# A change to a kernel

A Trainium2 kernel in raw Bass. Each change is traced through the code before it is run; then its result is given, and at the end why.

## The inputs

From the reference program:

~~~python
D_MODEL = 1024
BATCH = 1
SEQ = 256
DEPTH = 2
HEAD_DIM = 64
ATTN_SCALE = HEAD_DIM ** -0.5
ROPE_THETA = 10000.0
Q_BLOCK = 128
NEG_INF = -1e30
NORM_EPS = 1e-6
A_HEADS = D_MODEL // (4 * HEAD_DIM)
A_KV_HEADS = max(1, A_HEADS // 2)
A_WINDOW = 128
B_HEADS = D_MODEL // (4 * HEAD_DIM)
B_KV_HEADS = 1
CMP_STRIDE = 16
CMP_LEN = 2 * CMP_STRIDE
CMP_HIDDEN = 4 * HEAD_DIM
SLC_LEN = 64
SLC_TOPK = 16
NSA_WINDOW = 512
SLC_FORCED_SCORE = 1e9
C_HEAD_DIM = 128
C_HEADS = D_MODEL // (2 * C_HEAD_DIM)
CONV_WIDTH = 4
GDN_CHUNK = 64
D_FF_RAW = -(-8 * D_MODEL // 3)
D_FF = -(-D_FF_RAW // 256) * 256
A_Q = A_HEADS * HEAD_DIM
A_KV = A_KV_HEADS * HEAD_DIM
B_Q = B_HEADS * HEAD_DIM
B_KV = B_KV_HEADS * HEAD_DIM
B_GATES = 3 * B_HEADS
C_QK = C_HEADS * C_HEAD_DIM
MIX_WIDTH = A_Q + B_Q + C_QK
IN_SPLITS = (A_Q, A_KV, A_KV, B_Q, B_KV, B_KV, B_KV, B_KV, B_KV, B_KV, B_GATES, 3 * C_QK, C_QK, C_HEADS, C_HEADS)
IN_WIDTH = sum(IN_SPLITS)
N_HEADS = 16
A_HEADS_2 = 8
def setup_inputs(seed=0):
    out = dict(first_inputs(seed))
    for name, value in second_inputs(seed + 1).items():
        if name != "x":
            out[name + "_2"] = value
    return out
def setup_inputs(seed=0):
    import zlib
    import numpy as np
    out = dict(_drawn_inputs(seed))
    spreads = {}
    factors = {'attn_sinks': 5.828,
     'cmp_pe_k': 8.0,
     'cmp_pe_v': 3.861,
     'idx_k_norm_2': 3.211,
     'ffn_norm_2': 2.752,
     'conv_b_2': 2.769,
     'final_norm_2': 2.835}
    for name, (base, spread) in spreads.items():
        noise = np.random.default_rng([zlib.crc32(name.encode()), seed]).standard_normal(out[name].shape)
        drawn = base * np.exp(spread * noise) if base else spread * noise
        out[name] = jnp.asarray(drawn.astype(out[name].dtype))
    for name, factor in factors.items():
        out[name] = (out[name] * factor).astype(out[name].dtype)
    return out
~~~

## The kernel

This version passes the check below. Parts that the changes do not touch are left out, as marked.

~~~python
import concourse.bass as bass
from concourse import mybir
from contextlib import ExitStack
F32 = mybir.dt.float32
F32R = mybir.dt.float32r
ALU = mybir.AluOpType
ACT = mybir.ActivationFunctionType
AX = mybir.AxisListType
P = 128
S = 256
QT = S // P
D = 1024
# ... lines 13 to 27 left out
NEG = -1e30
N_CMP = S // 16 - 1
CMP_PAIRS = 16
GH = 4
GD = 128
NCH = QT * GH
# ... lines 34 to 47 left out
CN = dict(cos=(0, 256), sin=(256, 256), ident=(512, 128), rot=(640, 128), ones=(768, 128), halves=(896, 128),
          upper=(1024, 128), strict=(1152, 128), levels=(1280, 896), causal0=(2176, 128), band1=(2304, 256),
          causal1=(2560, 256), cmp_mask=(2816, 30), cmp_valid=(2846, 30), final1=(2876, 8), final2=(2884, 8),
# ... lines 51 to 63 left out
def hybrid_then_mixture(nc, xT, c, vec1, vec2, consts, dist, table, ada, w_mix, w_tok, w_cmp, w_out, w_gu, w_dn,
# ... lines 65 to 127 left out
    with ctx:
# ... lines 129 to 137 left out
        arena = sb("arena", [P, 23104])
# ... lines 139 to 152 left out
        pT = sb("pT", [P, 2, QT, NG * P])
# ... lines 154 to 174 left out
        def view(at, *shape):
            size = 1
            for n in shape:
                size *= n
            flat = arena[:, at:at + size]
            if len(shape) == 1:
                return flat
            if len(shape) == 2:
                return flat.rearrange("p (a b) -> p a b", a=shape[0])
            return flat.rearrange("p (a b c) -> p a b c", a=shape[0], b=shape[1])
        conv_in = view(0, 12, S + 3)
        conv = view(3108, 12, S)
        kn = view(0, NCH, GD)
        kb = view(1024, NCH, GD)
        vb = view(2048, NCH, GD)
        qn = view(3072, NCH, GD)
        kbg = view(4096, GH, GD)
        qd = view(4608, GH, GD)
        kd = view(5120, GH, GD)
        act_T = view(0, FT, S)
        cv = view(FT * S, 2, 2, S)
        tok = view(6656, 3, NCH, GD)
        kbqT = view(6656, NCH, 2, GD)
        knT = view(8704, NCH, GD)
        qdT = view(0, GH, GD)
        Dm = view(10240, NCH, P)
        MT = view(21056, NCH, P)
        QKT = view(1024, NCH, P)
        MbT = view(13312, 2, NCH, P)
        X = view(15360, NCH, P)
# ... lines 205 to 212 stand in the diff
        sq_tok = view(17408, NCH, GD)
        o_n = view(15360, NCH, GD)
        raw = view(21056, 8, S)
        dist_sb = view(21056, 2, BIAS_W)[0:33]
        tab_rows = view(21824, 2, BIAS_W)[0:16]
        rot = view(14336, 7, S)
        xpe = view(16384, 2, CMP_PAIRS * N_CMP).rearrange("p a (k n) -> p a k n", k=CMP_PAIRS)
        tmp = sg
        acc = view(18432, 2, CH)
        late_sums = view(18432, CH)
        ada_late = view(19008, KT, CH)
        qk2 = view(0, 25, S)
        vv2 = view(12800, QT, 1024)
        bias2 = view(14912, 2, 16, S)
        wi = view(6400, QT, 16)
        max8 = view(6432, 8)
        rel = mix[:, :, :].rearrange("p (a s) n -> p a s n", a=2)
        score, work, selm = h[:, 0:2, :], h[:, 2:4, :], h[:, 4:6, :]
        bank = ctx.enter_context(nc.psum_tensor("bank", [P, 8, 512], F32))
        def vec(l, name):
            at, n = V1[name]
            return v1[:, l, at:at + n]
        def vec_b(l, name):
            at, n = V2[name]
            return v2[:, l, at:at + n]
        def const(name):
            at, n = CN[name]
            return cn[:, at:at + n]
        ident = const("ident")
        upper = const("upper")
# ... lines 243 to 255 left out
        acc_ready = sem("acc_ready")
# ... lines 257 to 306 left out
        state_ready = sem("state_ready")
        state_copied = sem("state_copied")
# ... lines 309 to 331 left out
        dve_chain = sem("dve_chain")
# ... lines 333 to 340 left out
        def hybrid_units(l):
            us = []
            for qt in range(QT):
                qs, w = slice(qt * P, qt * P + P), P * (qt + 1)
                rows = [(0, LO), (1, LO), (0, HI), (1, HI)]
                us.append(dict(
                    q=[rot[r, t, qs] for t, r in rows], k=[rot[r, 2, 0:w] for _, r in rows], w=w,
                    bias=over(const("causal0") if qt == 0 else const("band1"), NG), sink=vec(l, "sink"),
# ... lines 349 to 352 left out
            for qt in range(QT):
                qs, w = slice(qt * P, qt * P + P), P * (qt + 1)
                causal = over(const("causal0") if qt == 0 else const("causal1"), NG)
                cm = const("cmp_mask")[:, qt * N_CMP:(qt + 1) * N_CMP]
                cval = const("cmp_valid")[:, qt * N_CMP:(qt + 1) * N_CMP]
# ... lines 358 to 373 left out
        def biased_units(q0, k0, v0, groups, bset, g0, sel):
            us = []
            for g in range(groups):
                for qt in range(QT):
# ... lines 378 to 380 left out
                    us.append(dict(
# ... lines 382 to 384 left out
                        sel=over(selm[:, qt, 0:w], NG) if sel else None,
# ... lines 386 to 477 left out
        def _(pe):
# ... lines 479 to 538 left out
            def tokens_chunk(name, nn, j):
                for part in range(2):
# ... lines 541 to 543 left out
                    for qt in range(QT):
# ... lines 545 to 548 left out
                        if part == 1 or qt == QT - 1:
                            last.then_inc(gemm_ready, 1)
            def norm_sums(n):
                for k in range(KT):
                    if k % 2 == 0:
                        pe.wait_ge(sq_ready, 4 * n + k // 2 + 1)
                    last = nc.tensor.matmul(bank[:, 7, 0:S], const("ones"), h[:, k, :],
                                            start=(k == 0), stop=(k == KT - 1))
                last.then_inc(ssq_ready, 1)
            def modulations(m0, m1):
                for m in range(m0, m1):
                    pe.wait_ge(acc_ready, m + 1)
                    for t in range(4):
                        at = MOD_COL + 4 * m + t
                        sums_m = acc[:, m % 2, :] if ada_at[m] is not None else late_sums
                        last = nc.tensor.matmul(bank[:, 7, at:at + 1], sums_m[:, t * P:t * P + P],
                                                const("ones")[:, 0:1], start=True, stop=True)
                    last.then_inc(mod_ready, 1)
            def attention(name, m_next=None):
                u0, u1 = stages[name]
                def scores(u):
                    U = units[u]
                    if u >= 2:
                        pe.wait_ge(logits_done, u - 1)
                    for s in range(NG):
                        last = nc.tensor.matmul(bank[:, 2 * (u % 2) + s // 2, (s % 2) * S:(s % 2) * S + U["w"]],
                                                U["q"][s], U["k"][s], start=True, stop=True)
                    last.then_inc(scores_ready, 1)
                def transposes(u):
                    pe.wait_ge(probs_ready, u + 1)
                    if u >= 1:
                        pe.wait_ge(pt_ready, u)
                    for kt, n in key_tiles(u):
                        for s in range(NG):
                            last = nc.tensor.transpose(bank[0:n, 4 + kt, s * P:s * P + P],
                                                       lg[:, u % DEPTH, s, kt * P:kt * P + n], ident)
                    last.then_inc(trans_ready, 1)
                def values(u):
                    U = units[u]
                    pe.wait_ge(pt_ready, u + 1)
                    if U["start"] and evacs_before(u):
                        pe.wait_ge(o_evac, evacs_before(u))
                    tiles = key_tiles(u)
                    for lo, hi, v in U["pv"]:
                        for kt, n in tiles:
                            last = nc.tensor.matmul(
                                bank[0:HD, 6, lo * P:hi * P], v(kt), pT[0:n, u % 2, kt, lo * P:hi * P],
                                start=U["start"] and kt == 0, stop=U["end"] and kt == tiles[-1][0])
                    last.then_inc(pv_done, 1)
                for u in range(u0, u0 + DEPTH):
                    scores(u)
                for u in range(u0, u1):
                    if m_next and u == u0 + 2:
                        modulations(m_next, m_next + 1)
                    transposes(u)
                    if u + DEPTH < u1:
                        scores(u + DEPTH)
                    values(u)
# ... lines 607 to 612 left out
            def token_major(l, j0, j1):
                pe.wait_ge(silu_ready, 3 * (l + 1))
                for j in range(j0, j1):
                    group(l, j, [conv[:, 4 * (j // 2) + hd, (j % 2) * P:(j % 2) * P + P] for hd in range(GH)])
            def log_decays(l):
                pe.wait_ge(g_ready, l + 1)
                pe.wait_ge(gt_copied, 13 * l + 4)
                pe.wait_ge(rope_done, 7 * (l + 1))
                nc.tensor.matmul(bank[:, 3, 0:NCH], upper, small[:, 96:96 + NCH], start=True, stop=True)
                for ch in range(NCH):
                    last = nc.tensor.matmul(bank[:, 4 + ch // 4, (ch % 4) * P:(ch % 4) * P + P], gB[:, ch, :], upper,
                                            start=True, stop=True)
                last.then_inc(gc_ready, 1)
            def delta_net(l, m_next):
                u_end = stages[f"hybrid{l}"][1]
                pe.wait_ge(logits_done, u_end)
                pe.wait_ge(pt_ready, u_end)
                pe.wait_ge(o_evac, evacs_before(u_end))
                pe.wait_ge(scaled, l + 1)
                lists = [[kb[:, 4 * cc + i, :] for i in range(4)] for cc in range(2)] \
                    + [[kn[:, 4 * cc + i, :] for i in range(4)] for cc in range(2)] \
                    + [[qn[:, 4 * cc + i, :] for i in range(4)] for cc in range(2)] + [[qd[:, i, :] for i in range(4)]]
                for j, srcs in enumerate(lists):
                    group(l, 6 + j, srcs)
                pe.wait_ge(gt_copied, 13 * (l + 1))
                for ch in range(NCH):
                    last = nc.tensor.matmul(bank[:, KQ_BANKS[ch // 2], (ch % 2) * S:(ch % 2) * S + S], knT[:, ch, :],
                                            kbqT[:, ch, :, :].rearrange("p a n -> p (a n)"), start=True, stop=True)
# ... lines 641 to 648 stand in the diff
                            pe.wait_ge(x_upd, l * 2 * LEVELS + 2 * (lv - 1) + half + 1)
                        for i in range(4):
                            ch = 4 * half + i
                            last = nc.tensor.matmul(bank[:, half, i * P:i * P + P], MbT[:, lv % 2, ch, :],
                                                    X[:, ch, :] if lv else ident, start=True, stop=True)
                        last.then_inc(t1_ready, 1)
                    for half in range(2 if lv else 0):
                        pe.wait_ge(t1_copied, l * 2 * (LEVELS - 1) + 2 * (lv - 1) + half + 1)
                        for i in range(4):
                            ch = 4 * half + i
                            if lv < LEVELS - 1:
                                nc.tensor.matmul(bank[:, 2 + half, i * P:i * P + P], XT[:, ch, :], T1[:, ch, :],
                                                 start=True, stop=True)
                            last = nc.tensor.matmul(bank[:, 4 + half, i * P:i * P + P], T1[:, ch, :], XT[:, ch, :],
                                                    start=True, stop=True)
                        last.then_inc(dx_ready, 1)
                pe.wait_ge(x_upd, (l + 1) * 2 * LEVELS)
                for ch in range(NCH):
                    nc.tensor.matmul(bank[:, ch // 4, (ch % 4) * P:(ch % 4) * P + P], XT[:, ch, :], vb[:, ch, :],
                                     start=True, stop=True)
                for i in range(GH):
                    last = nc.tensor.matmul(bank[:, 2, i * P:i * P + P], kbg[:, i, :], XT[:, GH + i, :],
                                            start=True, stop=True)
                last.then_inc(u_ready, 1)
                pe.wait_ge(u_copied, l + 1)
                for i in range(GH):
                    last = nc.tensor.matmul(bank[:, 3, i * P:i * P + P], kd[:, i, :], U[:, i, :], start=True, stop=True)
                last.then_inc(state_ready, 1)
                for i in range(GH):
                    last = nc.tensor.matmul(bank[:, 4, i * P:i * P + P], QKT[:, i, :], U[:, i, :], start=True, stop=True)
                last.then_inc(o_ready, 1)
                pe.wait_ge(state_copied, l + 1)
                for i in range(GH):
                    last = nc.tensor.matmul(bank[:, 5, i * P:i * P + P], wT[:, i, :], st[:, i, :], start=True, stop=True)
                last.then_inc(ws_ready, 1)
                pe.wait_ge(vnew_ready, l + 1)
                for i in range(GH):
                    nc.tensor.matmul(bank[:, 6, i * P:i * P + P], qdT[:, i, :], st[:, i, :], start=True, stop=False)
# ... lines 687 to 692 stand in the diff
            def projection(name, done):
                pe.wait_ge(mix_ready, done)
                for nn in range(2):
                    columns_chunk(name, nn, 4 * nn, (hi_T, mix_lo))
            def up(name, first, m_next=None):
                ph = phases[name]
                u0, t0 = ph["u0"], ph["t0"]
                def one(j, split, free):
                    for part in range(2):
                        pe.wait_ge(w_lo_ready, split + part)
                        w = split_half(u0 + 2 * j + part, CH // 2)
                        if j + part == 0:
                            pe.wait_ge(gemm_freed, free + 1)
                            first_tiles(w, (hi_T, h_lo), first)
                            continue
                        for m in range(2):
                            pe.wait_ge(gemm_freed, free + 2 * part + m)
                            channel_tile(bank[:, 2 * part + m, 0:S], w, m * P, (hi_T, h_lo)).then_inc(gemm_ready, 1)
                turns = 11 // SLOTS
                pe.wait_ge(gemm_freed, t0)
                with pe.Fori(0, turns) as i:
                    for j in range(SLOTS):
                        one(j, i * (2 * SLOTS) + u0 + 2 * j + 1, i * (4 * SLOTS) + t0 + 4 * j - 3)
                for j in range(SLOTS * turns, 11):
                    if m_next:
                        modulations(m_next + j - SLOTS * turns, m_next + j - SLOTS * turns + 1)
                    one(j, u0 + 2 * j + 1, t0 + 4 * j - 3)
            def down(name, done):
                ph = phases[name]
                for j in range(KT):
                    if name == "dn0" and j in NEXT_ADA:
# ... lines 724 to 726 left out
                        modulations(m, m + 1)
# ... lines 728 to 746 left out
            modulations(0, ADA_FIRST)
            n = 0
            for l in range(L1):
# ... lines 750 to 755 left out
                def rotate(j):
                    if 8 <= j < 14:
# ... lines 758 to 761 left out
                        nc.tensor.matmul(bank[:, 4 + t % 2, 0:S], const("rot"), raw[:, t, :], start=True, stop=True)\
                            .then_inc(rot_ready, 1)
                for nn in range(5):
                    if nn == 4:
                        modulations(m, m + 1)
                    columns_chunk(f"in{l}", nn, 4 * nn, (hi_T, h_lo), norm_end[n] - KT, rotate)
                modulations(m + 1, m + 2)
                tokens_chunk(f"in{l}", 5, 20)
                for qt in range(QT):
                    tile_free(f"tok{l}", qt)
                for part in range(2):
                    u = phases[f"tok{l}"]["u0"] + part
                    half_in(u)
                    for qt in range(QT):
                        last = token_tile(bank[:, (22 + qt) % 4, 0:TOKW], split_half(u, TOKW), 0, TOKW, (hi_T, h_lo), qt,
                                          KT // 2 * part, KT // 2)
                        if part == 1 or qt == QT - 1:
# ... lines 779 to 804 left out
                modulations(m + 2, m + 3)
# ... lines 806 to 808 left out
                attention(f"hybrid{l}", m + 3)
# ... lines 810 to 817 left out
            for l, name in enumerate(("even", "odd")):
# ... lines 819 to 827 left out
                if l == 0:
                    tile_free("tail", 0)
                    for part in range(2):
# ... lines 831 to 836 left out
                        for qt in range(QT):
                            last = token_tile(bank[:, 1 + qt, 0:16], w, P, P + 16, (hi_T, h_lo), qt, KT // 2 * part, KT // 2)
                            if part == 1 or qt == QT - 1:
                                last.then_inc(gemm_ready, 1)
                    pe.wait_ge(ki_sq, 1)
                    nc.tensor.matmul(bank[:, 7, 0:S], const("halves"), tmp[:, 0, :], start=True, stop=True)\
# ... lines 843 to 845 left out
                    for i in range(QT * 4):
# ... lines 847 to 856 left out
                    pe.wait_ge(ix_relu, QT * 4)
                else:
                    pe.wait_ge(gemm_freed, phases["o1"]["t0"])
                attention(name)
# ... lines 861 to 867 left out
        def _(act):
            ch = Chain(act, act_chain)
            def norm_squares(n):
# ... lines 871 to 883 left out
                nc.scalar.activation(std[:, :], bank[:, 7, 0:S], ACT.Sqrt, bias=const("eps"), scale=1.0 / D)\
# ... lines 885 to 913 left out
            def attention(name):
                u0, u1 = stages[name]
                def exps(u):
                    U, b = units[u], u % DEPTH
                    act.wait_ge(logits_done, u + 1)
                    for s in range(NG):
                        last = nc.scalar.activation(lg[:, b, s, 0:U["w"]], lg[:, b, s, 0:U["w"]], ACT.Exp,
                                                    bias=negm[:, b, s:s + 1], accum_out=sums[:, b, s:s + 1])
                    if U["sink"] is not None:
                        last = nc.scalar.activation(esink[:, b, :], esink[:, b, :], ACT.Exp)
                    last.then_inc(exps_done, 1)
                def copy_pt(u):
                    act.wait_ge(trans_ready, u + 1)
                    if u >= 2:
                        act.wait_ge(pv_done, u - 1)
                    for kt, m in key_tiles(u):
                        last = nc.scalar.activation(pT[0:m, u % 2, kt, :], bank[0:m, 4 + kt, :], ACT.Copy)
                    last.then_inc(pt_ready, 1)
                exps(u0)
                exps(u0 + 1)
                for u in range(u0, u1):
                    copy_pt(u)
                    if u + 2 < u1:
                        exps(u + 2)
# ... lines 938 to 941 left out
            def token_major(l, j0, j1):
                for j in range(j0, j1):
                    group(l, j, tok[:, j // 2, GH * (j % 2):GH * (j % 2) + GH, :])
# ... lines 945 to 953 left out
            def decays(l):
                act.wait_ge(g_arg, 4 * l + 3)
                nc.scalar.activation(small[:, 128:144], small[:, 128:144], ACT.Sqrt, bias=const("eps")).then_inc(g_fun, 1)
# ... lines 957 to 960 left out
            def delta_net(l):
                act.wait_ge(o_evac, evacs_before(stages[f"hybrid{l}"][1]))
                nc.scalar.activation(hi_T[:, 0:4, :], mix[:, 0:4, :], ACT.Copy).then_inc(mix_hi_ready, 1)
                for cc in range(2):
                    group(l, 6 + cc, kbqT[:, GH * cc:GH * cc + GH, 0, :])
                for cc in range(2):
                    group(l, 8 + cc, knT[:, GH * cc:GH * cc + GH, :])
                for cc in range(2):
                    group(l, 10 + cc, kbqT[:, GH * cc:GH * cc + GH, 1, :])
# ... lines 970 to 972 left out
                for lv in range(1, LEVELS):
                    for half in range(2):
                        act.wait_ge(t1_ready, l * 2 * LEVELS + 2 * lv + half + 1)
# ... lines 976 to 983 left out
                nc.scalar.activation(wT, bank[:, 2, :].rearrange("p (a n) -> p a n", a=4), ACT.Copy).then_inc(u_copied, 1)
                act.wait_ge(state_ready, l + 1)
                nc.scalar.activation(st, bank[:, 3, :].rearrange("p (a n) -> p a n", a=4), ACT.Copy)\
                    .then_inc(state_copied, 1)
                for cc in range(2):
                    act.wait_ge(o_ready, 2 * l + cc + 1)
                    for i in range(GH):
                        at = GH * cc + i
# ... lines 992 to 994 left out
                    at = slice(152 + GH * cc, 156 + GH * cc)
                    nc.scalar.activation(small[:, at], small[:, 144 + GH * cc:148 + GH * cc], ACT.Sqrt,
                                         bias=const("eps"), scale=1.0 / GD).then_inc(o_std, 1)
# ... lines 998 to 1019 left out
            for l in range(L1):
# ... lines 1021 to 1038 left out
                for qt in range(QT):
                    take(name, 20 + qt, z[:, qt, :], bank[:, qt, :], ACT.Silu)
                conv_silu(l, 2)
                for qt in range(QT):
                    take(f"tok{l}", qt, tokp[:, qt, :], bank[:, 2 + qt, 0:TOKW])
                act.wait_ge(gemm_freed, phases[f"out{l}"]["t0"])
                for qt in range(QT):
# ... lines 1046 to 1058 left out
                attention(f"hybrid{l}")
# ... lines 1060 to 1083 left out
            for l, name in enumerate(("even", "odd")):
# ... lines 1085 to 1089 left out
                for nn, kind in enumerate(phases[name]["kinds"]):
                    if kind == "tokens":
                        half = 0 if nn in (2, 4) else 1
                        high(u0 + 2 * nn + AHEAD)
                        for qt in range(QT):
# ... lines 1095 to 1104 left out
                if l == 0:
                    take("tail", 0, qk2[:, 24, :], bank[:, 0, 0:S])
                    for qt in range(QT):
# ... lines 1108 to 1113 left out
                    nc.scalar.activation(std[:, :], bank[:, 7, 0:S], ACT.Sqrt, bias=const("eps"), scale=1.0 / HD)\
                        .then_inc(ki_std, 1)
                    for i in range(QT * 4):
# ... lines 1117 to 1124 left out
                attention(name)
# ... lines 1126 to 1163 left out
        def _(dve):
# ... lines 1165 to 1169 left out
            def normalise_tile(k, scale, out, sig):
                V.scalar_tensor_tensor(out=out[:, k, :], in0=x[:, k, :], scalar=scale[:, k:k + 1], in1=rstd[:, :],
                                       op0=ALU.mult, op1=ALU.mult).then_inc(sig, 1)
# ... lines 1173 to 1176 left out
            def normalise(n, scale, shift=None, between=None):
# ... lines 1178 to 1183 left out
                for k in range(KT):
# ... lines 1185 to 1187 left out
                    else:
                        ins = V.scalar_tensor_tensor(out=h_lo[:, k, :], in0=h[:, k, :], scalar=shift[:, k:k + 1],
                                                     in1=hi_T[:, k, :].bitcast(F32), op0=ALU.add, op1=ALU.subtract)
# ... lines 1191 to 1212 left out
            def attention(name, steps=()):
                u0, u1 = stages[name]
                def logits(u):
# ... lines 1216 to 1221 left out
                    ch(V.scalar_tensor_tensor(out=out, in0=s_ps, scalar=SCALE, in1=U["bias"], op0=ALU.mult, op1=ALU.add))
                    if U.get("sel") is not None:
                        ch(V.tensor_tensor(out, out, U["sel"], ALU.add))
                    red = V.tensor_reduce(out=negm[:, b, :], in_=out, op=ALU.max, axis=AX.X, negate=True)
                    if U["sink"] is not None:
                        ch(red)
                        ch(V.scalar_tensor_tensor(out=negm[:, b, :], in0=U["sink"], scalar=-1.0, in1=negm[:, b, :],
                                                  op0=ALU.mult, op1=ALU.min))
                        red = V.tensor_tensor(esink[:, b, :], U["sink"], negm[:, b, :], ALU.add)
                    red.then_inc(logits_done, 1)
                def recip(u):
                    U, b = units[u], u % DEPTH
                    dve.wait_ge(exps_done, u + 1)
                    if U["sink"] is not None:
                        ch(V.tensor_tensor(sums[:, b, :], sums[:, b, :], esink[:, b, :], ALU.add))
                    r = V.reciprocal(rec[:, b, :], sums[:, b, :])
                    if U["gate"] is not None:
                        ch(r)
                        r = V.tensor_tensor(rec[:, b, :], rec[:, b, :], U["gate"], ALU.mult)
# ... lines 1241 to 1266 left out
            ga3 = ga.rearrange("p (c h) -> p c h", c=QT)
            def softplus(l):
                ch(V.tensor_tensor(ga3, tokp[:, :, A_COL:A_COL + 4], over(vec(l, "dt"), QT), ALU.add))
                ch(V.tensor_scalar(relu, ga, 0.0, None, ALU.max))
                ch(V.scalar_tensor_tensor(out=small[:, 80:88], in0=ga, scalar=-1.0, in1=ga, op0=ALU.mult, op1=ALU.min))
                V.tensor_copy(ga, small[:, 80:88]).then_inc(g_arg, 1)
                ch(V.tensor_copy(beta.rearrange("p (c h) -> p c h", c=QT),
                                 small[:, 0:32].rearrange("p (c n) -> p c n", c=QT)[:, :, 12:16]))
                dve.wait_ge(g_fun, 4 * l + 1)
                V.tensor_scalar(ga, ga, 1.0, None, ALU.add).then_inc(g_arg, 1)
                dve.wait_ge(g_fun, 4 * l + 2)
                ch(V.tensor_tensor(relu, relu, ga, ALU.add))
                ch(V.scalar_tensor_tensor(out=g.rearrange("p (c h) -> p c h", c=QT),
                                          in0=relu.rearrange("p (c h) -> p c h", c=QT), scalar=-1.0, in1=over(ea, QT),
                                          op0=ALU.mult, op1=ALU.mult))
                V.tensor_copy(gB, along(g, P)).then_inc(g_ready, 1)
                dve.wait_ge(gt_copied, 13 * l + 4)
                for qk in range(2):
                    ch(V.tensor_tensor(sq_tok, tok[:, qk], tok[:, qk], ALU.mult))
                    last = V.tensor_reduce(out=rqk[:, NCH * qk:NCH * qk + NCH], in_=sq_tok, op=ALU.add, axis=AX.X)
# ... lines 1287 to 1302 left out
            def operands(l):
                def step0():
                    dve.wait_ge(g_fun, 4 * l + 3)
                    ch(V.reciprocal(rqk, rqk))
                    ch(V.tensor_scalar(rqk[:, 0:NCH], rqk[:, 0:NCH], GD ** -0.5, None, ALU.mult))
                    dve.wait_ge(gt_copied, 13 * l + 6)
                    ch(V.tensor_tensor(qn, tok[:, 0], along(rqk[:, 0:NCH], GD), ALU.mult))
                def step1():
                    ch(V.tensor_tensor(kn, tok[:, 1], along(rqk[:, NCH:2 * NCH], GD), ALU.mult))
                def step2():
                    ch(V.tensor_tensor(vb, tok[:, 2], along(beta, GD), ALU.mult))
                def step3():
                    ch(V.tensor_tensor(kb, kn, along(beta, GD), ALU.mult))
                def step4():
                    dve.wait_ge(g_fun, 4 * l + 4)
                    ch(V.tensor_tensor(Dm, Dm, over(upper, NCH), ALU.mult))
                def step5():
                    ch(V.tensor_tensor(kbg, kb[:, GH:NCH], along(eg[:, GH:NCH], GD), ALU.mult))
                    ch(V.tensor_tensor(kd, kn[:, 0:GH], along(ekd[:, 0:GH], GD), ALU.mult))
                def step6():
                    V.tensor_tensor(qd, qn[:, GH:NCH], along(eg[:, GH:NCH], GD), ALU.mult).then_inc(scaled, 1)
                    dve.wait_ge(scaled, l + 1)
                return [step0, step1, step2, step3, step4, step5, step6]
            def delta_net(l, m_next):
                mix_low(3 * l + 1, slice(0, 4), slice(0, S))
                weigh(m_next)
                for b in range(4):
                    dve.wait_ge(kq_ready, 4 * l + b + 1)
                    ps = bank[:, KQ_BANKS[b], :].rearrange("p (i a n) -> p i a n", i=2, a=2)
                    ch.mark(V.tensor_tensor(MT[:, 2 * b:2 * b + 2], ps[:, :, 0, :], Dm[:, 2 * b:2 * b + 2], ALU.mult))
# ... lines 1333 to 1339 stand in the diff
                        if lv == 0:
                            dve.wait_ge(mb_ready, l * LEVELS + 1)
                            dve.wait_ge(t1_ready, l * 2 * LEVELS + half + 1)
                            ps = bank[:, half, :].rearrange("p (a n) -> p a n", a=4)
                            V.tensor_tensor(X[:, hs], over(ident, 4), ps, ALU.subtract)
                            V.tensor_tensor(XT[:, hs], over(ident, 4), MbT[:, 0, hs], ALU.subtract).then_inc(x_upd, 1)
                        else:
                            dve.wait_ge(dx_ready, l * 2 * (LEVELS - 1) + 2 * (lv - 1) + half + 1)
                            if lv < LEVELS - 1:
                                ps = bank[:, 2 + half, :].rearrange("p (a n) -> p a n", a=4)
# ... lines 1350 to 1355 stand in the diff
                    .then_inc(vnew_ready, 1)
                dve.wait_ge(z_scaled, l + 1)
                for cc in range(2):
                    dve.wait_ge(o_std, 2 * l + cc + 1)
                    at = slice(152 + GH * cc, 156 + GH * cc)
                    ch(V.reciprocal(small[:, at], small[:, at]))
                    for i in range(GH):
                        last = V.scalar_tensor_tensor(
                            out=o_n[:, GH * cc + i, :], in0=bank[:, 4 + 2 * cc, i * P:i * P + P],
                            scalar=small[:, 152 + GH * cc + i:153 + GH * cc + i],
                            in1=z[:, cc, i * GD:i * GD + GD], op0=ALU.mult, op1=ALU.mult)
                    last.then_inc(on_ready, 1)
                for cc in range(2):
                    cs = slice(cc * P, cc * P + P)
                    dve.wait_ge(mix_hi_ready, 3 * l + cc + 2)
                    V.tensor_tensor(mix_lo[:, 4:8, cs], bank[:, (13 + cc) % 4, :].rearrange("p (a n) -> p a n", a=4),
                                    hi_T[:, 4:8, cs].bitcast(F32), ALU.subtract).then_inc(mix_ready, 1)
            def residual(name, gate):
                ph = phases[name]
                each = 2 if ph["kinds"][0] == "down" else 1
                for k in range(KT):
                    if name == "dn0" and k in NEXT_ADA[:-1]:
                        weigh(ADA_L + 1 + NEXT_ADA.index(k))
                    if name == "dn0" and k == KT - 1:
# ... lines 1380 to 1385 left out
                    if gate is None:
                        ins = V.tensor_tensor(x[:, k, :], x[:, k, :], ps, ALU.add)
                    else:
                        ins = V.scalar_tensor_tensor(out=x[:, k, :], in0=ps, scalar=gate[:, k:k + 1], in1=x[:, k, :],
                                                     op0=ALU.mult, op1=ALU.add)
                    ins.then_inc(gemm_freed, 1)
                    used = range(ph["u0"] + 2 * k, ph["u0"] + 2 * k + 2) if each == 2 else [ph["u0"] + k // 2] * (k % 2)
                    for u in used:
                        if u < ph["u1"] - 1:
                            low(u + AHEAD)
            def weigh(m):
                at = ada_at[m]
                if at is None:
                    dve.wait_ge(late_in, 16 * (ada_alone.index(m) + 1))
                    dve.wait_ge(mod_ready, m)
                    w, out = ada_late, late_sums
                else:
                    dve.wait_ge(slot_in[at % SLOTS], 16 * (at // SLOTS + 1))
                    if m >= 2:
                        dve.wait_ge(mod_ready, m - 1)
                    w, out = ring[:, at % SLOTS, :].rearrange("p (k n) -> p k n", k=KT), acc[:, m % 2, :]
                ch(V.tensor_scalar(out, w[:, 0, :], c_silu[:, 0:1], None, ALU.mult))
                for k in range(1, KT):
                    ins = V.scalar_tensor_tensor(out=out, in0=w[:, k, :], scalar=c_silu[:, k:k + 1], in1=out,
                                                 op0=ALU.mult, op1=ALU.add)
# ... lines 1411 to 1416 stand in the diff
                                      vec(l, "ada_b")[:, 4 * m0:4 * m1], ALU.add)
                if read:
                    ins.then_inc(read, 1)
                    dve.wait_ge(read, 2 + 3 * l)
                else:
                    ch(ins)
            def norm_gain(l, part):
                return V.scalar_tensor_tensor(out=gain[:, l, part, :], in0=mod[:, l, 24 * part + 8:24 * part + 16],
                                              scalar=1.0, in1=vec(l, ("norm_mix", "norm_ffn")[part]),
                                              op0=ALU.add, op1=ALU.mult)
            V.memset(conv_in[:, :, 0:3], 0.0).then_inc(act_ready, 1)
            dve.wait_ge(act_ready, 1)
            dve.wait_ge(c_ready, 1)
            for m in range(ADA_FIRST):
                if m == 2:
                    rms(0)
                weigh(m)
            n = 0
            for l in range(L1):
                if l:
                    ch(V.memset(conv_in[:, :, 0:3], 0.0))
                if l == 0:
                    dve.wait_ge(consts_in, 16 * 3)
                    dve.wait_ge(mod_ready, ADA_FIRST)
                    modulation(0, 0, ADA_FIRST)
# ... lines 1442 to 1451 left out
                weigh(m)
                t0 = phases[f"in{l}"]["t0"]
                for t in range(6):
                    if t == 2:
                        weigh(m + 1)
                    dve.wait_ge(gemm_freed, t0 + t + 1)
                    dve.wait_ge(rot_ready, 6 * l + t + 1)
                    ch.mark(V.tensor_tensor(tmp[:, 0, :], raw[:, t, :], const("cos"), ALU.mult))
                    ch(V.tensor_tensor(tmp[:, 1, :], bank[:, 4 + t % 2, 0:S], const("sin"), ALU.mult))
                    V.tensor_tensor(rot[:, t, :], tmp[:, 0, :], tmp[:, 1, :], ALU.add).then_inc(rope_done, 1)
# ... lines 1462 to 1465 left out
                for kv, pe_name in enumerate(("pe_k", "pe_v")):
                    for two, rows in enumerate((LO, HI)):
                        base = raw[rows, 6 + kv, :].rearrange("p (n q a) -> p a q n", q=8, a=2)[:, two]
                        for hf in range(2):
                            last = V.tensor_tensor(
                                xpe[rows, kv, 8 * hf:8 * hf + 8, :], base[:, :, hf:hf + N_CMP],
                                along(vec(l, pe_name)[rows, 8 * hf:8 * hf + 8], N_CMP), ALU.add)
                    last.then_inc(xpe_ready, 1)
                cw = vec(l, "conv").rearrange("p (j t) -> p j t", j=4)
                for part in range(3):
                    dve.wait_ge(gemm_freed, t0 + 8 + 4 * part + 4)
                    for tap in range(4):
                        if tap:
                            ch.wait()
                        for t in range(4 * part, 4 * part + 4):
                            src, wt = conv_in[:, t, tap:tap + S], cw[:, tap, t:t + 1]
                            if tap == 0:
                                ins = V.tensor_scalar(conv[:, t, :], src, wt, None, ALU.mult)
                            else:
                                ins = V.scalar_tensor_tensor(out=conv[:, t, :], in0=src, scalar=wt, in1=conv[:, t, :],
                                                             op0=ALU.mult, op1=ALU.add)
# ... lines 1487 to 1491 left out
                ch(V.tensor_scalar(small[:, 0:32], small[:, 0:32], 1.0, None, ALU.add))
                ch(V.reciprocal(small[:, 0:32], small[:, 0:32]))
                softplus(l)
                weigh(m + 2)
                decays(l)
                weigh(m + 3)
                attention(f"hybrid{l}", operands(l))
# ... lines 1499 to 1506 left out
                def gate_chunk(j, turn=None):
                    step = 0 if turn is None else turn * (4 * SLOTS)
                    tiles = 0 if turn is None else turn * (2 * SLOTS)
                    for b in range(2):
# ... lines 1511 to 1514 left out
                        V.tensor_tensor(act_T[:, at, :], sg[:, b, :].rearrange("p (a n) -> p a n", a=1),
                                        bank[:, 2 * b + 1, 0:S].rearrange("p (a n) -> p a n", a=1), ALU.mult)\
# ... lines 1517 to 1521 left out
                weigh(m + 6)
# ... lines 1523 to 1525 left out
                for j in range(SLOTS * turns, 11):
                    if j == SLOTS * turns:
                        weigh(m + 7)
# ... lines 1529 to 1531 left out
                if l == 0:
                    weigh(ADA_L)
# ... lines 1534 to 1536 left out
            normalise_into(n, const("final1"), x, x_ready)
            low(phases["dn1"]["u1"] - 1 + AHEAD)
            n += 1
            for l, name in enumerate(("even", "odd")):
                normalise(n, vec_b(l, "norm_attn"))
                for u in range(phases[name]["u0"], phases["tail" if l == 0 else name]["u1"]):
                    low(u + AHEAD)
                if l == 0:
                    dve.wait_ge(ki_std, 1)
                    ch(V.reciprocal(rstd[:, :], std[:, :]))
                    V.scalar_tensor_tensor(out=qk2[:, 24, :], in0=qk2[:, 24, :], scalar=const("knorm"), in1=rstd[:, :],
                                           op0=ALU.mult, op1=ALU.mult).then_inc(ki_ready, 1)
                    ch(V.tensor_scalar(wi, wi, 16 ** -0.5, None, ALU.mult))
                    for i in range(QT * 4):
                        qt, g, w = i // 4, i % 4, P * (i // 4 + 1)
                        dve.wait_ge(ix_relu, i + 1)
                        for s in range(NG):
                            col = wi[:, qt, NG * g + s:NG * g + s + 1]
                            src = rel[:, i % 2, s, 0:w]
                            if g == 0 and s == 0:
                                ins = V.tensor_scalar(score[:, qt, 0:w], src, col, None, ALU.mult)
                            else:
                                ins = V.scalar_tensor_tensor(out=score[:, qt, 0:w], in0=src, scalar=col,
                                                             in1=score[:, qt, 0:w], op0=ALU.mult, op1=ALU.add)
                            if s == NG - 1:
                                ins.then_inc(ix_acc, 1)
# ... lines 1563 to 1577 stand in the diff
                normalise(n + 1, vec_b(l, "norm_ffn"))
                ph = phases[f"up{l}"]
                cw = vec_b(l, "conv_w").rearrange("p (j t) -> p j t", j=3)
                def value_chunk(j, turn=None):
                    step = 0 if turn is None else turn * (4 * SLOTS)
                    tiles = 0 if turn is None else turn * (2 * SLOTS)
                    for b in range(2):
                        dve.wait_ge(cv_ready, tiles + FT * l + 2 * j + b + 1)
                        for tap in (1, 0):
                            shift = 2 - tap
                            for half in range(2):
                                at = 4 * j + 2 * b + half
                                at = slice(at, at + 1) if turn is None else bass.ds(turn * (4 * SLOTS) + at, 1)
                                if tap == 0:
                                    dve.wait_ge(tap_done, step + 2 * FT * l + 4 * j + 2 * b + half + 1)
                                V.scalar_tensor_tensor(out=cv[:, b, half, shift:S], in0=bank[:, 2 * b + half, 0:S - shift],
                                                       scalar=cw[:, tap, at], in1=cv[:, b, half, shift:S],
                                                       op0=ALU.mult, op1=ALU.add)\
                                    .then_inc(tap_done if tap else gemm_freed, 1)
                        low(ph["u0"] + 2 * j + b + AHEAD, turn)
                    for b in range(2):
                        dve.wait_ge(sg_ready, tiles + FT * (L1 + l) + 2 * j + b + 1)
                        dve.wait_ge(gemm_freed, step + ph["t0"] + 4 * j + 2 * b + 2)
                        at = 2 * j + b
                        at = slice(at, at + 1) if turn is None else bass.ds(turn * (2 * SLOTS) + at, 1)
                        V.tensor_tensor(act_T[:, at, :], sg[:, b, :].rearrange("p (a n) -> p a n", a=1),
                                        cv[:, b, 0, :].rearrange("p (a n) -> p a n", a=1), ALU.mult).then_inc(act_ready, 1)
# ... lines 1605 to 1613 left out
            normalise_into(n, const("final2"), h, h_ready)
        @block.gpsimd
        def _(pool):
            ch = Chain(pool, pool_chain)
            G = nc.gpsimd
            def attention(name):
                u0, u1 = stages[name]
                for u in range(u0, u1):
                    U, b, w = units[u], u % DEPTH, units[u]["w"]
                    pool.wait_ge(rec_ready, u + 1)
                    out = lg[:, b, :, 0:w]
                    ins = G.tensor_tensor(out, out, along(rec[:, b, :], w), ALU.mult)
                    if U.get("valid") is not None:
                        ch(ins)
                        ins = G.tensor_tensor(out, out, U["valid"], ALU.mult)
                    ins.then_inc(probs_ready, 1)
# ... lines 1630 to 1635 left out
            for l in range(L1):
# ... lines 1637 to 1640 left out
                attention(f"hybrid{l}")
                pool.wait_ge(gemm_freed, phases[f"in{l}"]["t0"] + 22)
                z4 = z.rearrange("p c (h n) -> p (c h) n", h=GH)
                G.tensor_tensor(z4, z4, over(vec(l, "gnorm"), NCH), ALU.mult).then_inc(z_scaled, 1)
                pool.wait_ge(mt_ready, l + 1)
                for lv in range(LEVELS):
                    if lv >= 2:
                        pool.wait_ge(x_upd, l * 2 * LEVELS + 2 * (lv - 1))
                    lm = const("levels")[:, lv * P:lv * P + P]
                    G.tensor_tensor(MbT[:, lv % 2], MT, over(lm, NCH), ALU.mult).then_inc(mb_ready, 1)
# ... lines 1651 to 1657 left out
            for name in ("even", "odd"):
                attention(name)
def shape_constants():
# ... lines 1661 to 1677 left out
    parts["causal0"] = np.where(j <= i, 0.0, NEG)
    parts["band1"] = np.where((k <= i + P) & (k > i), 0.0, NEG)
    parts["causal1"] = np.where(k <= i + P, 0.0, NEG)
    end = np.arange(N_CMP)[None, :] * 16 + 31
    ok = np.concatenate([end <= i + P * qt for qt in range(QT)], axis=1)
    parts["cmp_mask"] = np.where(ok, 0.0, NEG)
# ... lines 1684 to 1694 left out
    dist[32, 0] = np.where(seen, 0.0, NEG)
    times = ((d <= 128) * 1 + (d % 4 == 0) + (d % 16 == 0)) * seen
    dist[32, 1] = np.where(times > 0, np.log(np.maximum(times, 1)), NEG)
# ... lines 1698 to 1742 left out
    parts.update(final1=cols(a["final_norm"]), final2=cols(a["final_norm_2"]),
                 knorm=np.concatenate([knorm, knorm])[:, None])
# ... lines 1745 to 1771 left out
~~~

## The check

Each version is built for the chip and then run in the instruction-level simulator with its race detector on. The run must end, and the outputs must be finite and agree with the reference within bounds. A version can fail by a data race, a semaphore race, a deadlock, NaN or inf, wrong values, a read of memory that it has not written, or a refusal by the build. The simulator fills memory that was never written with NaN and refuses most reads of bytes that still belong to an earlier tile.

## Change 1, to the kernel above

~~~diff
--- before.py
+++ after.py
@@ -205,8 +205,8 @@
         XT = view(16384, NCH, P)
         T1 = view(17408, NCH, P)
         U = view(3072, NCH, GD)
-        wT = view(18432, GH, P)
-        st = view(18944, GH, GD)
+        wT = view(512, GH, P)
+        st = view(12800, GH, GD)
         z = view(19456, QT, GH * GD)
         tokp = view(20480, QT, TOKW)
         gB = view(13312, NCH, P)
@@ -641,8 +641,8 @@
                     if ch % 2:
                         last.then_inc(kq_ready, 1)
                 for lv in range(LEVELS):
-                    if lv in (3, 5):
-                        modulations(m_next + lv // 2 - 1, m_next + lv // 2)
+                    if lv == 3:
+                        modulations(m_next, m_next + 1)
                     pe.wait_ge(mb_ready, l * LEVELS + lv + 1)
                     for half in range(2):
                         if lv:
@@ -687,6 +687,7 @@
                     last = nc.tensor.matmul(bank[:, 6, i * P:i * P + P], QKT[:, GH + i, :], U[:, GH + i, :],
                                             start=False, stop=True)
                 last.then_inc(o_ready, 1)
+                modulations(m_next + 1, m_next + 2)
                 for cc in range(2):
                     pe.wait_ge(on_ready, 2 * l + cc + 1)
                     group(l, 13 + cc, [o_n[:, GH * cc + i, :] for i in range(GH)])
@@ -1333,7 +1334,6 @@
                     ch.mark(V.tensor_tensor(QKT[:, 2 * b:2 * b + 2], ps[:, :, 1, :], Dm[:, 2 * b:2 * b + 2], ALU.mult))
                 ch.wait()
                 V.tensor_tensor(MT, MT, over(const("strict"), NCH), ALU.mult).then_inc(mt_ready, 1)
-                weigh(m_next + 1)
                 for lv in range(LEVELS):
                     for half in range(2):
                         hs = slice(4 * half, 4 * half + 4)
@@ -1350,6 +1350,7 @@
                                 V.tensor_tensor(X[:, hs], X[:, hs], ps, ALU.subtract)
                             ps = bank[:, 4 + half, :].rearrange("p (a n) -> p a n", a=4)
                             V.tensor_tensor(XT[:, hs], XT[:, hs], ps, ALU.subtract).then_inc(x_upd, 1)
+                weigh(m_next + 1)
                 dve.wait_ge(u_copied, l + 1)
                 dve.wait_ge(ws_ready, l + 1)
                 V.tensor_tensor(U[:, GH:NCH], U[:, GH:NCH], bank[:, 5, :].rearrange("p (a n) -> p a n", a=4), ALU.subtract)\
@@ -1411,6 +1412,14 @@
                     if k < KT - 1:
                         ch(ins)
                 ins.then_inc(acc_ready, 1)
+            def highest(qt):
+                w = P * (qt + 1)
+                mask = const("causal0") if qt == 0 else const("causal1")
+                ch(V.tensor_tensor(work[:, 0, 0:w], score[:, qt, 0:w], mask, ALU.add))
+                for r in range(8):
+                    ch(V.max(max8, work[:, r % 2, 0:w]))
+                    ch(V.match_replace(work[:, (r + 1) % 2, 0:w], max8, work[:, r % 2, 0:w], -3e38))
+                ch(V.tensor_scalar(selm[:, qt, 0:w], work[:, 0, 0:w], -2e38, NEG, ALU.is_gt, ALU.mult))
             def modulation(l, m0, m1, read=None):
                 at = MOD_COL + 4 * ADA_L * l
                 ins = V.tensor_tensor(mod[:, l, 4 * m0:4 * m1], bank[:, 7, at + 4 * m0:at + 4 * m1],
@@ -1563,15 +1572,8 @@
                                 dve.wait_ge(ix_acc, i + 1)
                             else:
                                 ch(ins)
-                        if g == 3:
-                            mask = const("causal0") if qt == 0 else const("causal1")
-                            ch(V.tensor_tensor(work[:, 0, 0:w], score[:, qt, 0:w], mask, ALU.add))
-                            for r in range(8):
-                                ch(V.max(max8, work[:, r % 2, 0:w]))
-                                ch(V.match_replace(work[:, (r + 1) % 2, 0:w], max8, work[:, r % 2, 0:w], -3e38))
-                            ch(V.tensor_scalar(selm[:, qt, 0:w], work[:, 0, 0:w], -2e38, NEG, ALU.is_gt, ALU.mult))
                     dve.wait_ge(bias_in, 32)
-                attention(name)
+                attention(name, [lambda qt=qt: highest(qt) for qt in range(QT)] if l == 0 else ())
                 for i in range(2):
                     mix_low(3 * L1 + 2 * l + i + 1, slice(4 * i, 4 * i + 4), slice(0, S))
                 residual(f"o{l}", None)
~~~

### Trace

1. Hunks in order.
- Views: `wT` moves from arena columns 18432..18943 to 512..1023. `st` moves from 18944..19455 to 12800..13311.
- PE level loop: only `modulations(m_next, m_next + 1)` stays, at lv 3. The lv 5 call goes.
- PE tail: `modulations(m_next + 1, m_next + 2)` comes after `last.then_inc(o_ready, 1)`. It touches bank 7, `acc`, `acc_ready` and `mod_ready`.
- DVE `delta_net`: `weigh(m_next + 1)` leaves its place after `mt_ready` and goes after the level loop. It touches `ring`, `slot_in` and `acc`.
- DVE: new function `highest(qt)`, on `score`, `work`, `max8` and `selm`.
- DVE even layer: the `if g == 3` block goes, and `attention(name, ...)` gets two steps when l is 0.

2. Which bytes does the new `wT` share? `kn = view(0, NCH, GD)` covers 0..1023, so `wT` lies on `kn[:, 4:8]`. `qdT = view(0, GH, GD)` covers 0..511 and ends where `wT` starts. `kb`, later `QKT`, starts at 1024. The readers of `kn` are DVE step3 (`kb`) and step5 (`kd`), and the PE lists for groups 8 and 9. Step6 runs after them with `.then_inc(scaled, 1)`. The earlier DVE operations are chained by `ch`, and PE waits `pe.wait_ge(scaled, l + 1)` before it transposes.
The write of `wT` is the ACT copy of bank 2, whose output PE signals with `last.then_inc(u_ready, 1)`. The ACT wait itself is in a left-out line, but the copy's source is that matmul and the copy itself is unchanged. PE matmuls complete in program order, as the Trainium skill states for TensorE, so the transposes of `kn` are done by `u_ready`. No later instruction of `delta_net` reads `kn`. The overlay closes at `u_ready`.

3. Is `wT` overwritten before its reader? The reader is `wT[:, i, :], st[:, i, :]` into bank 5, followed by `ws_ready`. The next writers of 512..1023 are `act_T` (0..5631) in the up phase and, for the second layer, `conv_in` (0..3107). DVE waits `ws_ready` before the U subtraction, and `on_ready`, `mix_ready` and the projection all follow. `qdT`, written by group 12, is disjoint. That closes.

4. Which bytes does the new `st` share? The neighbours are `Dm` 10240..11263, and `gB` and `MbT` from 13312. `kbqT` ends at 8703, `knT` and `tok` at 9727, `conv` at 6179, and `rot` starts at 14336. In the hybrid layers 12800..13311 belongs to no other printed view. Of the printed views only `vv2 = view(12800, QT, 1024)` covers it, and that belongs to the later even and odd layers. PE reads `st` for bank 5 and for bank 6 (`qdT ... st`) before `o_ready`, and `vv2` is filled from a gemm that comes much later on PE. Both views stay inside the 23104-column arena. Closed.

5. Why the move matters: `acc = view(18432, 2, CH)` with CH at 512 covers 18432..19455, which held the old `wT` and `st`. The late `weigh` writes `acc` while ACT writes `wT` and `st`. With the old addresses that would collide; with the new ones it does not. `T1` ends at 18431 and `z` begins at 19456, so neither touches `acc`.

6. Do the modulation counts agree? Before, lv 3 gave `m_next + 0` and lv 5 gave `m_next + 1`. Now lv 3 gives `m_next` and the tail gives `m_next + 1`. The order of `mod_ready` and `acc_ready` increments is unchanged. DVE order is `weigh(m_next)` before the kq products, then all levels, then `weigh(m_next + 1)`. PE at lv 3 waits `acc_ready` at `m_next + 1`, which the first weigh supplies before any level. The second weigh waits `mod_ready` at `m_next`, which the modulation of `m_next - 1` raised during the hybrid attention (`attention(f"hybrid{l}", m + 3)`). `acc` slot `(m_next + 1) % 2` is then free.

7. Is there a cycle at the tail? PE: x_upd, u_ready, u_copied, state_ready, first o_ready, state_copied, ws_ready, vnew_ready, second o_ready, then modulations. DVE: last x_upd, weigh, u_copied, ws_ready, vnew_ready. The weigh waits only for `slot_in` and an old `mod_ready`, so vnew_ready needs nothing from the moved modulation. PE's wait on `acc_ready` is met by a weigh that precedes `vnew_ready` on DVE. The ring refill code is left out, but the weigh keeps its place among DVE ring consumers, since the level loop has no `low`. No cycle appears.

8. Does bank 7 collide? After `state_ready` the tail uses banks 4, 5, 6 and, for groups 13 and 14, banks 1 and 2 (`(13 + cc) % 4`). ACT and DVE read 4 and 6 at that time. The bank 7 matmuls are `start=True, stop=True` on single columns. The Trainium skill says `first_mm` clears bits and not data, so columns of earlier m stay. The read in `modulation` is called after `delta_net`; its call lines are left out. The increment count that it can wait for is unchanged.

9. What did the removed weigh separate on DVE? After `mt_ready` the next operation is lv 0, which waits `mb_ready` and `t1_ready`. Pool produces `MbT` only after `mt_ready`, so nothing relied on the weigh as spacing. At its new place the weigh follows the XT subtraction and touches only `ring`, `c_silu` and `acc`. The U subtraction waits its own semaphores.

10. `highest`: is `score` complete? At s = 3 each i raises `ix_acc`, and the context shows `dve.wait_ge(ix_acc, i + 1)`; other s use `ch(ins)`. After i = 7 both qt rows are written. In `highest`, round 0 reads work[0] and writes work[1]. Round 7 reads work[1] and writes work[0], and the final line reads `work[:, 0]`. Every operation is chained, widths are 128 and 256, and the operations are the old ones on the same operands. `lambda qt=qt` binds 0 and 1. `highest(1)` reuses `work` and `max8` behind the chain.

11. Is `selm` written before `logits` reads it? The step schedule (1241 to 1266) and the even unit list (after 386) are left out. Layout evidence: `qk2` has 25 tiles, and value chunks use `half = 0 if nn in (2, 4) else 1`. This fits even as two sets of 8 heads, each q, k, v, then 8 indexer tiles and tile 24. With NG = 4 the first set is 2 groups × 2 qt = 4 units. `sel` is an argument per `biased_units` call, so one set can run without selection. If the plain set comes first, the first `selm` read is in `logits(u0 + 4)`. With a two-unit lead that is issued around u0 + 2, after one step at u0 and one at u0 + 1. If the selected set came first, `logits(u0)` would add stale h. The printed lines do not decide this.

12. Does another engine touch `h` or `rel` meanwhile? Attention output goes to `mix`, which aliases `rel`; `highest` reads `score` only, so `rel` is already consumed. `max8` at 6432..6439 lies beyond `qk2` (ends 6399) and `wi` (ends 6431). ACT's next squares into `h` wait for the residual, which follows the attention. PE waits `logits_done` and Pool waits `rec_ready`, so both merely wait longer; the steps wait on no semaphore of theirs. The odd layer passes `()`, the default.

13. No printed line shows a fault. The riskiest access is the `selm` read in `logits`, closed if the unselected four units come first, as the layout suggests. The `wT` overlay on `kn` closes at `u_ready`. The forecast is a pass, with wrong values as the remaining risk.

Verdict before the run: it passes the check (chance of passing: 86 in 100).

### Result

The version passed the check.

## Why change 1 passed

A near version failed with a data race:

~~~text
RaceCondition: Single-core race (core 0)
WRITE(arena) without proper synchronization with prior op WRITE(arena) which is DVE instruction #305, but this WRITE is only synchronized with DVE instructions through #297.
[cut]
~~~

From that version to this one:

~~~diff
--- before.py
+++ after.py
@@ -206,6 +206,6 @@
         T1 = view(17408, NCH, P)
         U = view(3072, NCH, GD)
-        wT = view(18432, GH, P)
-        st = view(18944, GH, GD)
+        wT = view(512, GH, P)
+        st = view(12800, GH, GD)
         z = view(19456, QT, GH * GD)
         tokp = view(20480, QT, TOKW)
~~~

The easiest place to break was `weigh(m_next + 1)`, now after the level loop. It writes `acc[:, 1, :]`, arena columns 18944 to 19455 with `CH` at 512 (as `modulations` slices four runs of `P`). Before the change it ran ahead of the levels, so every later `x_upd` covered its writes, and `modulations` at lv 5 consumed the sum before `u_ready`. Now only `x_upd` orders DVE ahead of the ACT copies into `wT` and `st`, and the weigh follows the last `x_upd`.

The line that keeps it right is `st = view(12800, GH, GD)`. The near version kept 18432 and 18944, exactly the two halves of `acc`. Its message reports an arena write synchronized with DVE only through #297, against DVE #305. A weigh issues eight instructions, so #297 is likely the last `XT` subtraction and #305 the weigh's last write. The other write is likely ACT's copy into `st`; the message does not say which.

At 512, `wT` lies on `kn[:, 4:8]`, whose reads end before `u_ready`. At 12800, `st` meets no other printed view but `vv2`, used in later layers. The deciding rule, that overlapping writes by two engines need a semaphore path, comes from code and message.

On a chip. No chip run of this version is shown, and a pass in the simulator leaves that open.

The trace in hindsight. The forecast was right, and step 5 decided it: it names `acc` over the old `wT` and `st` and the late weigh as the writer, which the near version's race confirms. Steps 2 to 4 close the new addresses against the printed views, and their column bounds recount correctly.

Step 11 rests on left-out lines: the step schedule and the order of the even units are guessed, and the result shows only that no `selm` read came too early in the simulator. Step 6 also assumes an unprinted `m_next`, step 7 leaves the ring refill unseen, and step 12's claim about the next squares into `h` rests on left-out code. The pass settles those doubts for the simulator. Step 13 ranked `selm` riskiest, while the near version broke at the arena overlay.

To carry over. When a write to a scratch buffer moves past the semaphore increment that used to cover it, list every view of the same arena columns and check that each other engine's write there is still ordered after it. If a view is moved instead, find the last reader of its new columns.
